# A change to a kernel

A Trainium2 kernel in raw Bass. Each change is traced through the code before it is run; then its result is given, and at the end why.

## The inputs

From the reference program:

~~~python
D_MODEL = 1024
BATCH = 1
SEQ = 256
DEPTH = 2
CHUNK = 64
PLE_DIM = 256
EPS = 1e-6
NEG_INF = -1e30
RET_HEADS = 4
RET_QK_DIM = 64
RET_V_DIM = 128
RET_ROPE_THETA = 10000.0
CA_HEADS = 8
CA_HEAD_DIM = 64
CA_BACK_CHUNKS = 8
CA_MAX_REL = 128
SW_Q_HEADS = 16
SW_KV_HEADS = 2
SW_HEAD_DIM = 64
SW_WINDOW = 128
SW_BACK_CHUNKS = SW_WINDOW // CHUNK - 1
ROPE_THETA = 500000.0
ROPE_DIM = SW_HEAD_DIM // 4
MOE_GROUPS = 4
MOE_EXPERTS_PER_GROUP = 4
MOE_TOP_K = 2
MOE_D_FF = 512
N_EVEN = (DEPTH + 1) // 2
N_ODD = DEPTH // 2
EVEN_IN_WIDTH = 2 * RET_HEADS * RET_QK_DIM + 2 * RET_HEADS * RET_V_DIM + 3 * CA_HEADS * CA_HEAD_DIM
EVEN_MIX_WIDTH = RET_HEADS * RET_V_DIM + CA_HEADS * CA_HEAD_DIM
ODD_IN_WIDTH = (SW_Q_HEADS + 2 * SW_KV_HEADS) * SW_HEAD_DIM
ODD_MIX_WIDTH = SW_Q_HEADS * SW_HEAD_DIM
kernel_name = "hybrid_streaming_retention_chunkattn_swa_hmoe"
~~~

The reference program's inputs, by name, type and shape:

~~~text
x: float32 [1, 256, 1024]
p: float32 [2, 1, 256, 256]
norm_mix: float32 [2, 1024]
norm_ffn: float32 [2, 1024]
norm_ple: float32 [2, 1024]
final_norm: float32 [1024]
even_w_in: float32 [1, 1024, 3072]
even_ret_gn: float32 [1, 512]
even_rel_bias: float32 [1, 8, 257]
even_w_out: float32 [1, 1024, 1024]
odd_w_qkv: float32 [1, 1024, 1280]
odd_b_qkv: float32 [1, 1280]
odd_sinks: float32 [1, 16]
odd_w_out: float32 [1, 1024, 1024]
odd_b_out: float32 [1, 1024]
moe_w_group: float32 [2, 1024, 4]
moe_b_group: float32 [2, 4]
moe_w_router: float32 [2, 1024, 4, 4]
moe_b_router: float32 [2, 4, 4]
moe_w_gate: float32 [2, 4, 4, 1024, 512]
moe_w_up: float32 [2, 4, 4, 1024, 512]
moe_w_down: float32 [2, 4, 4, 512, 1024]
ple_w_proj: float32 [2, 256, 1024]
ple_w_gate: float32 [2, 1024, 1024]
~~~

## The kernel

This version passes the check below. Parts that the changes do not touch are left out, as marked.

~~~python
from contextlib import ExitStack
import numpy as np
import concourse.bass as bass
from concourse import mybir
F32 = mybir.dt.float32
F32R = mybir.dt.float32r
I32 = mybir.dt.int32
ALU = mybir.AluOpType
ACT = mybir.ActivationFunctionType
AX = mybir.AxisListType
P = 128
D = 1024
KD = D // P
SEQ = 256
TT = SEQ // P
# ... lines 16 to 19 left out
CH = 8
HD = 64
SH, SKV = 16, 2
ROT = 16
MAXREL = 128
REL_W = 3 * P - 1
G, E = 4, 4
NE = G * E
FF = 512
KF = FF // P
PD = 256
BLK = 64
SLOTS = 2 * SEQ
LAST = SLOTS - BLK
MAXOV = 8
NSLOT = 9
UN = 4096
U_IN, U_OUT0 = 0, 9
U_MOE0 = 12
U_GATE0, U_HALVES0, U_QKV, U_OUT1 = 60, 62, 63, 65
# ... lines 40 to 47 stand in the diff
    slot, before, landed, second = {}, {}, {}, {}
    last, firsts, seconds = {}, [0] * NSLOT, [0] * NSLOT
    def place(n, s):
        slot[n], before[n] = s, last.get(s)
        last[s] = n
        firsts[s] += 32 if n in (U_OUT1, U_OUT1 + 1) else 16
        landed[n] = firsts[s]
        if any(u0 <= n < u0 + 3 * NE for u0 in (U_MOE0, U_MOE1)):
            seconds[s] += 16
            second[n] = seconds[s]
    for n in range(6):
# ... lines 59 to 67 stand in the diff
SLOT, BEFORE, LANDED, SECOND = place_units()
C_ID, C_LOW, C_ONE, C_M0, C_LESS = 0, 128, 256, 384, 512
C_COSR, C_SINR, C_COSO, C_SINO, C_REV, C_PM = 528, 656, 784, 816, 848, 852
C_N = 853
# ... lines 72 to 81 left out
        half = dim // 2
# ... lines 83 to 108 left out
def odd_group(n):
    t, j = divmod(n, 4)
    par, g = divmod(j, SKV)
    return t, g, [8 * g + par + 2 * i for i in range(4)]
OV_STEPS = {"products": ["gate_up", "turned", "y", "scattered"],
            "copies": ["rows", "tanh", "y_out"],
            "vectors": ["spread", "gates", "ag", "act", "first_onehots", "onehots", "hidden", "y_low"]}
def ov_count(b, step):
    name = next(n for n in OV_STEPS if step in OV_STEPS[n])
# ... lines 118 to 123 stand in the diff
          odd_w_qkv, odd_b_qkv, odd_sinks, odd_w_out, odd_b_out, moe_w_group, moe_b_group, moe_w_router,
          moe_b_router, moe_w_gate, moe_w_up, moe_w_down, ple_w_proj, ple_w_gate, const, decay, flip, out, rel_rows):
# ... lines 126 to 128 left out
    with ExitStack() as ctx:
        def sb(name, shape, dt=F32):
            return ctx.enter_context(nc.sbuf_tensor(name, shape, dt))
        named = {}
        def sem(name):
            if name not in named:
                named[name] = ctx.enter_context(nc.semaphore(name))
            return named[name]
        W = sb("weights", [P, NSLOT, UN])
        H = sb("residual", [P, TT, D])
        XB = sb("normalised", [P, 2 * TT * D])
        C = sb("constants", [P, C_N])
# ... lines 141 to 145 left out
        ST = sb("norm_stats", [P, 7, 6])
        NSK = sb("minus_sinks", [P, SH])[:, :]
        HALF = sb("minus_half", [P, 8])
        RT = sb("router_temps", [P, 480])
        TBL = sb("block_table", [1, 17 + 2 * MAXOV], I32)
        with nc.sbuf_tensor("arena", [P, 7936], F32) as AR:
            pass
        with nc.sbuf_tensor("rows_split", [P, 2, TT, D], F32R) as HL:
            pass
# ... lines 155 to 178 stand in the diff
        B = [ctx.enter_context(nc.psum_tensor(f"bank{n}", [P, 512], F32)) for n in range(8)]
        XT = XB[:, TT * D:2 * TT * D].rearrange("p (k s) -> p k s", k=KD)
        ident = C[:, C_ID:C_ID + P]
        def ar(a, b):
            return AR[:, a:b]
        SCR = W[:, 6:8, :].rearrange("p n u -> p (n u)")
# ... lines 185 to 195 left out
        REL = AR[0:CH, 7168:7168 + 768]
# ... lines 197 to 200 left out
        SC0 = [SCR[:, 3072 + 512 * n:3584 + 512 * n] for n in range(2)]
        PT0 = [SCR[:, 4096 + 512 * n:4608 + 512 * n] for n in range(2)]
# ... lines 203 to 209 left out
        HR0 = RT[:, 180:182]
# ... lines 211 to 224 left out
        IOTA = XB[:, 2048:2048 + SLOTS]
# ... lines 226 to 235 stand in the diff
        OUTB = ar(5120, 7168).rearrange("p (t n) -> p t n", t=TT)
        def rstd(kn, t):
            return ST[:, kn, 4 + t:5 + t]
        def tok(t):
            return slice(t * P, (t + 1) * P)
# ... lines 241 to 244 left out
        def unit(n):
            return W[:, SLOT[n], :]
# ... lines 247 to 268 left out
        def ov_sem(l, name):
            return sem(f"ov{l}_{name}")
# ... lines 271 to 275 left out
        def _(sp):
# ... lines 277 to 288 left out
            def rows(n, w, a):
                put(n, unit(n).rearrange("p (k n) -> p k n", k=KD), w[:, a:a + 512].rearrange("(k p) n -> p k n", p=P))
# ... lines 291 to 296 left out
            def load(srcs, e, m, dst, done):
                s = srcs[m][e]
                if m < 2:
                    sp.dma_start(dst, s.rearrange("(p k) f -> p (k f)", p=P)).then_inc(done, 16)
# ... lines 301 to 303 left out
            def experts(l, u0):
                srcs = (wg_d, wu_d, wd_d)
                def load_half(e, m, n, half, done):
# ... lines 307 to 311 left out
                    sp.dma_start(dst, src).then_inc(done, 16)
                def half_reusable(n, half):
# ... lines 314 to 319 left out
                    else:
# ... lines 321 to 326 stand in the diff
                        half_reusable(n, half)
                        load_half(e, 2, n, half, (landed, second_landed)[half](n)[0])
                def load_part(e, m, half):
                    n = u0 + 3 * e + m
                    half_reusable(n, half)
                    load_half(e, m, n, half, (landed, second_landed)[half](n)[0])
                for e in range(NE):
                    if e == 3:
                        load_part(3, 0, 0)
                        load_part(3, 0, 1)
                        sp.wait_ge(sem("side_copied"), 4 * l + 2)
                        sp.dma_start(side_product[l, :, 0, :], XB[:, 0:D]).then_inc(sem("side_first_stored"), 16)
                        sp.wait_ge(sem("side_copied"), 4 * l + 4)
# ... lines 340 to 351 stand in the diff
                                load_part(e, m, half)
                        if e == 1 + l:
                            sp.wait_ge(*((sem("ret_out"), 2), (sem("pv1_ready"), 8))[l])
                            for k in range(2):
                                sp.dma_start(WPL[k], ple_w_proj[l, k * P:(k + 1) * P, :]).then_inc(sem("side_weights_landed"), 16)
# ... lines 357 to 359 left out
                sp.wait_ge(sem("table_ready"), 2 * l + 2)
                novf = sp.value_load(TBL[0:1, 16:17], min_val=0, max_val=MAXOV - 1)
                with sp.If(novf > 0):
                    sp.wait_ge(sem("y_ready"), NE * (l + 1))
                    sp.wait_ge(sem("gate_up_ready"), NE * (l + 1))
                    sp.wait_ge(ov_sem(l, "used"), 1)
                    with sp.Fori(0, novf) as b:
                        e = sp.value_load(TBL[0:1, bass.ds(b + (17 + MAXOV), 1)], min_val=0, max_val=NE - 1)
                        sp.wait_ge(ov_sem(l, "used"), b + 1)
                        for m in range(3):
                            load(srcs, e + l * NE, m, W[:, m, :], ov_sem(l, "landed"))
                    sp.wait_ge(sem("moe_ready"), 2 * l + 2)
            sp.dma_start(H[:, 0, :], x[0, 0:P, :]).then_inc(sem("x0_landed"), 16)
            order = [0, 512, 1536, 2048, 2560, 1024]
            for quarter in range(4):
                if quarter == 2:
                    sp.dma_start(H[:, 1, :], x[0, P:SEQ, :]).then_inc(sem("x1_landed"), 16)
# ... lines 377 to 391 left out
                sp.wait_ge(sem("side_second_stored"), 32 * (l + 1))
# ... lines 393 to 408 left out
        def _(pool):
            pool.iota(PT0[0][:, 0:P], [[1, P]], base=0, channel_multiplier=-1,
                      allow_small_or_imprecise_dtypes=True).then_inc(sem("half_set"), 1)
# ... lines 412 to 441 left out
            def experts(l):
# ... lines 443 to 453 stand in the diff
                else:
# ... lines 455 to 470 left out
        def _(pe):
            def transposes(kn, t, banks):
                if kn == 0:
                    pe.wait_ge(sem(f"x{t}_landed"), 16)
                else:
                    pe.wait_ge(sem("h_updates"), h_done(kn - 1, t))
# ... lines 477 to 574 left out
                pe.wait_ge(sem("mix0T_by_act"), t + 1)
# ... lines 576 to 584 stand in the diff
            first_quarter(0)
            first_quarter(1)
# ... lines 587 to 649 left out
            def experts(l, u0):
# ... lines 651 to 657 left out
                def side_turned():
# ... lines 659 to 700 left out
                def gathered(group, t):
# ... lines 702 to 705 left out
                    for k in range(4 * group, 4 * group + 4):
# ... lines 707 to 711 left out
                        if t == 1:
                            mm.then_inc(sem("rows_ready"), 1)
                def spread():
                    pe.wait_ge(sem("gates_ready"), l + 1)
                    pe.wait_ge(sem("rows_by_act"), 4 * (l + 1))
                    pe.wait_ge(sem("rows_by_dve"), 4 * (l + 1))
# ... lines 718 to 722 left out
                def gate_up(bank, rows, slots, second, halves, parts=(0, 1)):
                    for k in range(4 * parts[0], 4 * parts[-1] + 4):
                        if k == KD // 2:
                            second()
                        for j in range(2):
                            a = k * FF + j * (FF // 2)
                            mm = pe.matmul(bank[j * BLK:(j + 1) * BLK, :].rearrange("p (m f) -> p m f", m=2), rows[:, k, :],
                                           W[:, slots, a:a + FF // 2], start=(k == 0), stop=(k == KD - 1))
                        if k == KD // 2 - 1 and halves is not None:
                            mm.then_inc(halves, 1)
                    return mm
                def turned_back():
# ... lines 735 to 759 stand in the diff
                    s, w = landed(n)
                    pe.wait_ge(s, w)
                def wait_second(*ns):
                    for n in ns:
                        s, w = second_landed(n)
                        pe.wait_ge(s, w)
                def second_half(e, n):
# ... lines 767 to 772 stand in the diff
                    if e == 1:
                        pe.wait_ge(sem("srow_copied"), l + 1)
                    pe.wait_ge(sem("act_ready"), v)
                    if v >= 2:
                        pe.wait_ge(sem("actt_ready"), v - 1)
                    turned_back().then_inc(sem("act_turned"), 1)
# ... lines 779 to 786 stand in the diff
                    if 2 <= e < NE:
                        pe.wait_ge(sem("xe_ready"), v(1))
                        pe.wait_ge(sem("act_ready"), v(-1))
                        n = u0 + 3 * e
# ... lines 791 to 796 left out
                    if 2 <= e < NE - 1:
# ... lines 798 to 813 stand in the diff
                    n = u0 + 3 * e
# ... lines 815 to 818 left out
                def other_rows(e):
                    n = u0 + 3 * e
                    pe.wait_ge(sem("xe_ready"), NE * l + e + 1)
                    gate_up(B[gu_bank(e)], XE[:, e], pair(n), lambda: wait_second(n, n + 1), None, (1,))\
                        .then_inc(sem("gate_up_ready"), 1)
# ... lines 824 to 829 stand in the diff
                other_rows(0)
# ... lines 831 to 836 left out
                with pe.If(novf > 0):
                    pe.wait_ge(sem("ys_low_ready"), NE * (l + 1))
                    pe.drain().then_inc(ov_sem(l, "used"), 1)
                    with pe.Fori(0, novf) as b:
                        pe.wait_ge(ov_sem(l, "landed"), b * 48 + 48)
                        ov_wait(pe, l, b, "rows")
                        gate_up(B[4], XO, slice(0, 2), lambda: None, None).then_inc(ov_sem(l, "products"), 1)
                        ov_wait(pe, l, b, "act")
# ... lines 845 to 859 stand in the diff
                    pe.wait_ge(sem("xT_by_act" if half else "xT_by_dve"), 2 * kn + t + 1)
# ... lines 861 to 989 left out
        def _(act):
            def squares(kn, t):
                if kn == 0:
                    act.wait_ge(sem(f"x{t}_landed"), 16)
                else:
                    act.wait_ge(sem("h_updates"), h_done(kn - 1, t))
                if 2 * kn + t > 0:
                    act.wait_ge(sem("squares_ready"), 2 * kn + t)
                act.activation(JUNK, H[:, t, :], ACT.Square, accum_out=ST[:, kn, t:t + 1]).then_inc(sem("squares_ready"), 1)
            def xt_evac(kn, t, bank):
                act.wait_ge(sem("hT_ready"), 2 * (2 * kn + t) + 2)
                for kk in range(4):
                    i = act.activation(XT[:, 4 + kk, tok(t)], B[bank][:, tok(kk)], ACT.Copy, scale=NW[:, kn, 4 + kk:5 + kk])
                i.then_inc(sem("xT_by_act"), 1)
            def copy(dst, src):
# ... lines 1005 to 1016 stand in the diff
            dst = {0: STG[0], 1: RVV, 2: STG[1], 3: STG[0], 4: AV}
# ... lines 1018 to 1034 left out
            def pt_evac0(g):
                act.wait_ge(sem("pt0_ready"), g + 1)
                if g >= 2:
                    act.wait_ge(sem("pv0_ready"), g - 1)
# ... lines 1039 to 1045 stand in the diff
                copy(XT[:, 4:8, tok(t)], quad(B[2 * t])).then_inc(sem("mix0T_by_act"), 1)
            in_evac(0)
            in_evac(1)
            act.wait_ge(sem("rqk_turned"), 2)
            copy(RT4[:, 2:4, :].rearrange("p c s -> p (c s)"), B[5][:, :]).then_inc(sem("rqkT_by_act"), 1)
# ... lines 1051 to 1053 left out
            copy(AQT[:, 2:4, :].rearrange("p c s -> p (c s)"), B[5][:, :]).then_inc(sem("aqkT_by_act"), 1)
            act.wait_ge(sem("aqk_turned"), 4)
            copy(AKT[:, 2:4, :].rearrange("p c s -> p (c s)"), B[5][:, :]).then_inc(sem("aqkT_by_act"), 1)
# ... lines 1057 to 1073 left out
            def experts(l, u0):
                kn = 3 * l + 1
                for t in range(TT):
# ... lines 1077 to 1080 left out
                    act.activation(HSP[0][:, t, :], H[:, t, :], ACT.Copy, scale=rstd(kn, t)).then_inc(sem("hs_high"), 1)
                    if t == 0:
                        act.wait_ge(sem("pT_ready"), l + 1)
                        copy(PINT.rearrange("p k s -> p (k s)"), B[1][:, :]).then_inc(sem("pT_copied"), 1)
                for t in range(TT):
                    for half in range(2):
                        act.wait_ge(sem("side_ready"), 4 * l + 2 * t + half + 1)
                        copy(SIDE[t][half], B[4 + 2 * t + half][:, :]).then_inc(sem("side_copied"), 1)
                def rows(e, off=None, part=slice(0, KD), done="xe_ready"):
                    if off is None:
                        off = act.value_load(TBL[0:1, e:e + 1], min_val=0, max_val=LAST)
# ... lines 1092 to 1097 stand in the diff
                act.wait_ge(sem("table_ready"), 2 * l + 1)
                offs = [act.value_load(TBL[0:1, e:e + 1], min_val=0, max_val=LAST) for e in range(2)]
                act.wait_ge(sem("side_first_stored"), 16 * (l + 1))
                for half in range(2):
                    rows_evac(4 * half)
                    rows_evac(4 * half + 2)
                    act.wait_ge(sem("rows_by_act"), 4 * l + 2 * half + 2)
                    act.wait_ge(sem("rows_by_dve"), 4 * l + 2 * half + 2)
                    for e in range(2):
                        rows(e, offs[e], slice(4 * half, 4 * half + 4), ("xe_first", "xe_ready")[half])
                    if half == 0:
                        act.wait_ge(sem("g_below_max"), l + 1)
# ... lines 1110 to 1115 stand in the diff
                def step(e):
                    v = NE * l + e
                    if e < NE:
# ... lines 1119 to 1121 left out
                        act.activation(TH, B[gu_bank(e)][:, 0:256], ACT.Tanh, scale=0.5).then_inc(sem("th_ready"), 1)
                    if e < NE - 2:
                        rows(e + 2)
                    if 1 <= e <= NE:
                        act.wait_ge(sem("y_ready"), v)
# ... lines 1127 to 1132 stand in the diff
                novf = act.value_load(TBL[0:1, 16:17], min_val=0, max_val=MAXOV - 1)
                with act.If(novf > 0):
                    act.wait_ge(sem("sc_done"), (NE - 1) * (l + 1))
                    with act.Fori(0, novf) as b:
                        off = act.value_load(TBL[0:1, bass.ds(b + 17, 1)], min_val=0, max_val=LAST)
                        act.wait_ge(ov_sem(l, "used"), b + 1)
                        copy(XO, XS[:, :, bass.ds(off, BLK)]).then_inc(ov_sem(l, "copies"), 1)
                        ov_wait(act, l, b, "gate_up")
                        act.activation(TH, B[4][:, 0:256], ACT.Tanh, scale=0.5).then_inc(ov_sem(l, "copies"), 1)
                        ov_wait(act, l, b, "y")
                        copy(YS[:, 0, :], B[7][:, :]).then_inc(ov_sem(l, "copies"), 1)
# ... lines 1144 to 1147 left out
            def gate_tanh(l, t, half):
# ... lines 1149 to 1212 left out
            for c, bank in enumerate((gate_bank(1, 1), 5)):
# ... lines 1214 to 1216 left out
                act.wait_ge(sem("h_updates"), h_done(5, 1) + c)
# ... lines 1218 to 1225 left out
            act.dma_start(out[0, tok(1), 0:512], OUTB[:, 1, 0:512]).then_inc(sem("stored"), 16)
        @block.vector
        def _(dve):
            steps = [0]
            def then(ins):
                steps[0] += 1
                ins.then_inc(sem("dve_steps"), 1)
                dve.wait_ge(sem("dve_steps"), steps[0])
# ... lines 1234 to 1238 left out
            def xt_evac(kn, t, bank):
                dve.wait_ge(sem("hT_ready"), 2 * (2 * kn + t) + 1)
                dve.tensor_tensor(XT[:, 0:4, tok(t)], quad(B[bank]), NW[:, kn, 0:4].unsqueeze(2).to_broadcast([P, 4, P]),
                                  ALU.mult).then_inc(sem("xT_by_dve"), 1)
# ... lines 1243 to 1262 stand in the diff
                if u == 3:
# ... lines 1264 to 1370 left out
            def experts(l, u0):
# ... lines 1372 to 1396 left out
                CNT, NBK, CI, NI, OFF = (RT[:, 308 + 16 * n:324 + 16 * n] for n in range(5))
                S1, S2 = t3(404, 1), t3(406, 1)
                OC, OFW = RT[:, 408:424], RT[:, 424:440]
                OVE, OVR, OVO, OVW, OC2 = (RT[:, 440 + 8 * n:448 + 8 * n] for n in range(5))
# ... lines 1401 to 1425 left out
                picked(100, 2.0, ALU.is_lt).then_inc(sem("chosen"), 1)
# ... lines 1427 to 1432 left out
                then(dve.tensor_tensor(OFF, CI, CNT, ALU.subtract))
                dve.wait_ge(sem("ranks_ready"), l + 1)
                then(dve.tensor_tensor(SLT, B[1][:, 0:32].rearrange("p (t e) -> p t e", t=TT),
                                       OFF.unsqueeze(1).to_broadcast([P, TT, NE]), ALU.add))
                dve.tensor_tensor(ORD, O1, SLT, ALU.mult)
# ... lines 1438 to 1444 stand in the diff
                                             op0=ALU.is_equal, op1=ALU.add).then_inc(sem("onehots_ready"), 1)
                one = slice(0, 1)
                then(dve.tensor_scalar(OFW, OFF, float(LAST), None, ALU.min))
                dve.tensor_copy(TBL[0:1, 0:NE], OFW[one]).then_inc(sem("table_ready"), 1)
                rows_low(1, 4, KD)
                def rows_evac(k):
                    dve.wait_ge(sem("rows_ready"), 8 * l + k + 1)
                    dve.tensor_scalar(XS[:, k, :], B[k][:, :], NW[:, kn, k:k + 1], None, ALU.mult).then_inc(sem("rows_by_dve"), 1)
# ... lines 1453 to 1456 left out
                dve.tensor_tensor(GB, LG, wide(GX, 4), ALU.subtract).then_inc(sem("g_below_max"), 1)
# ... lines 1458 to 1461 left out
                dve.tensor_tensor(SEC, M2, M1, ALU.subtract).then_inc(sem("second_below_first"), 1)
# ... lines 1463 to 1478 left out
                def hidden_turned(par, done):
# ... lines 1480 to 1501 left out
                dve.wait_ge(sem("side_second_stored"), 32 * (l + 1))
# ... lines 1503 to 1505 left out
                def step(e):
                    v = NE * l + e
                    if 2 <= e < NE:
                        dve.wait_ge(sem("ys_ready"), v - 1)
                        low_part(B[7], e % 2, sem("ys_low_ready"))
                    if 1 <= e <= NE:
                        dve.wait_ge(sem("act_turned"), v)
                        if v >= 3:
                            dve.wait_ge(sem("y_ready"), v - 2)
                        hidden_turned((e - 1) % 2, sem("actt_ready"))
# ... lines 1516 to 1518 left out
                    if e < NE:
# ... lines 1520 to 1524 left out
                        hidden_rows(e % 2, gu, sem("act_ready"))
                        if e >= 2:
                            dve.wait_ge(sem("sc_done"), (NE - 1) * l + e - 1)
                        onehots(e % 2, OC[:, e:e + 1], sem("pt2_ready"))
                    if 1 <= e < NE - 1:
                        dve.wait_ge(sem("pt2_ready"), v + 1)
# ... lines 1531 to 1537 stand in the diff
                    then(dve.scalar_tensor_tensor(out=NBK, in0=CNT, scalar=float(n * BLK), in1=NBK,
# ... lines 1539 to 1557 stand in the diff
                dve.tensor_copy(TBL[0:1, 17:17 + MAXOV], OVW[one])
                dve.tensor_copy(TBL[0:1, 17 + MAXOV:17 + 2 * MAXOV], OVE[one]).then_inc(sem("table_ready"), 1)
                row_slots(OC2, OVW, OVO, OVR, OVO, OVR)
                for e in range(6, NE + 1):
                    step(e)
                for e in (NE - 2, NE - 1):
                    dve.wait_ge(sem("ys_ready"), NE * l + e + 1)
                    low_part(B[7 if e < NE - 1 else 4], e % 2, sem("ys_low_ready"))
                dve.wait_ge(sem("table_ready"), 2 * l + 2)
                novf = dve.value_load(TBL[0:1, 16:17], min_val=0, max_val=MAXOV - 1)
                with dve.If(novf > 0):
                    dve.wait_ge(sem("sc_done"), (NE - 1) * (l + 1))
                    with dve.Fori(0, novf) as b:
                        vector = lambda step: (ov_sem(l, "vectors"), ov_count(b, step)[1])
                        slot_gates(0, OC2[:, bass.ds(b, 1)], vector("spread"), vector("gates"))
                        ov_wait(dve, l, b, "tanh")
                        dve.scalar_tensor_tensor(out=AG, in0=TH, scalar=1.0, in1=B[4][:, 0:256], op0=ALU.add, op1=ALU.mult)\
                            .then_inc(ov_sem(l, "vectors"), 1)
                        ov_wait(dve, l, b, "ag")
                        hidden_rows(0, B[4], ov_sem(l, "vectors"))
                        onehots(0, OC2[:, bass.ds(b, 1)], ov_sem(l, "vectors"), vector("first_onehots"))
                        ov_wait(dve, l, b, "turned")
                        hidden_turned(0, ov_sem(l, "vectors"))
                        ov_wait(dve, l, b, "onehots")
                        ov_wait(dve, l, b, "y_out")
# ... lines 1583 to 1594 stand in the diff
            def side(l):
                return unit((U_HALVES0, U_HALVES1)[l])[:, 0:TT * D].rearrange("p (t n) -> p t n", t=TT)
            def update(l, t, half):
                c = slice(half * 512, (half + 1) * 512)
# ... lines 1599 to 1603 left out
                dve.scalar_tensor_tensor(out=H[:, t, c], in0=THG[:, t, c], scalar=0.5, in1=H[:, t, c],
                                         op0=ALU.mult, op1=ALU.add).then_inc(sem("h_updates"), 1)
# ... lines 1606 to 1614 left out
            def qkv_add(t, m):
                bank, width = ((4, 5, 0), (6, 7, 1))[t][m], (512, 512, 256)[m]
# ... lines 1617 to 1716 left out
            dve.wait_ge(sem("h_updates"), h_done(3, 0) - 1)
# ... lines 1718 to 1742 left out
                                         op0=ALU.mult, op1=ALU.add).then_inc(sem("h_updates"), 1)
                if c == 0:
                    dve.wait_ge(sem("h_updates"), h_done(5, 1))
# ... lines 1746 to 1752 left out
            dve.wait_ge(sem("h_updates"), h_done(5, 1) + 1)
# ... lines 1754 to 1775 left out
~~~

## The check

Each version is built for the chip and then run in the instruction-level simulator with its race detector on. The run must end, and the outputs must be finite and agree with the reference within bounds. A version can fail by a data race, a semaphore race, a deadlock, NaN or inf, wrong values, a read of memory that it has not written, or a refusal by the build. The simulator fills memory that was never written with NaN and refuses most reads of bytes that still belong to an earlier tile.

## Change 1, to the kernel above

~~~diff
--- before.py
+++ after.py
@@ -40,8 +40,9 @@
 U_MOE1 = 69
 U_GATE1, U_HALVES1 = 117, 119
 SCRATCH = (6, 7, 8)
-MOE_SLOTS = ((2, 3, 4, 5, 6, 7, 8, 0, 1), (3, 4, 5, 6, 0, 7, 8, 1, 2))
-BETWEEN_SLOTS, END_SLOTS = (5, 6, 0, 7, 8, 1, 2), (6, 0, 7)
+MOE_SLOTS = (2, 3, 4, 5, 6, 7, 8, 0, 1)
+BETWEEN_SLOTS, END_SLOTS = (4, 5, 6, 7, 8, 0, 1), (4, 5, 6)
+OUTSIDE = (U_MOE0 + 8, U_MOE1 + 8)
 def expert_units(u0):
     return [u0, u0 + 1] + [u0 + n for e in range(1, NE) for n in (3 * e, 3 * e + 1, 3 * e - 1)] + [u0 + 3 * NE - 1]
 def place_units():
@@ -59,9 +60,9 @@
         place(n, n)
     for n in range(2):
         place(U_OUT0 + n, n)
-    for l, (u0, after, slots) in enumerate(((U_MOE0, U_GATE0, BETWEEN_SLOTS), (U_MOE1, U_GATE1, END_SLOTS))):
-        for q, n in enumerate(expert_units(u0)):
-            place(n, MOE_SLOTS[l][q % NSLOT])
+    for u0, after, slots in ((U_MOE0, U_GATE0, BETWEEN_SLOTS), (U_MOE1, U_GATE1, END_SLOTS)):
+        for q, n in enumerate(n for n in expert_units(u0) if n not in OUTSIDE):
+            place(n, MOE_SLOTS[q % NSLOT])
         for n, s in enumerate(slots):
             place(after + n, s)
     return slot, before, landed, second
@@ -118,6 +119,8 @@
     return name, b * len(OV_STEPS[name]) + (OV_STEPS[name].index(step) + 1)
 def gu_bank(e):
     return e if e < 2 else 4 + e % 2
+def sum_bank(t, half):
+    return 2 * (1 - t) + half
 def gate_bank(t, half):
     return (4, 0)[t] + half
 def build(nc, x, p, norm_mix, norm_ffn, norm_ple, final_norm, even_w_in, even_ret_gn, even_rel_bias, even_w_out,
@@ -155,24 +158,23 @@
         SROW = sb("token_slots", [P, 2, SEQ])[:, :, :]
         WROW = sb("token_gates", [P, 2, SEQ])[:, :, :]
         YS = sb("expert_outputs", [P, 2, FF], F32R)
-        GRIDS = sb("block_grids", [P, 4, 128])
         ACTO = sb("hidden_turned_odd", [P, KF, BLK])[:, :, :]
-        sb("hidden_turned_rest", [P, KF, BLK])
+        ACTT = (sb("hidden_turned", [P, KF, BLK])[:, :, :], ACTO)
         SPREAD = sb("spread_gates", [P, 2 * SEQ])[:, :]
         PTMP = SPREAD[:, 0:SEQ]
-        sb("rows_split_rest", [P, 512])
+        PT2 = sb("scatter_onehots", [P, 2, SEQ], F32R)
+        TH, US = (sb(name, [P, 256])[:, :] for name in ("gate_tanh", "hidden"))
+        AG = C[:, C_COSR:C_COSR + 256]
         PHT = sb("gather_onehots", [P, TT, SLOTS], F32R)
         with nc.sbuf_tensor("ple_weights_first", [P, D], F32) as WP0:
             pass
         XE = sb("expert_rows", [P, 2, KD, BLK])
         XO = XE[:, 0, :, :]
-        PT2 = sb("scatter_onehots", [P, 2, SEQ], F32R)
-        sb("side_turned", [P, 2 * SEQ])
+        XD = sb("weights_rest", [P, 2 * D])
+        WP1 = XD[:, D:2 * D]
         GATES = sb("slot_gates", [P, 2])
-        with nc.sbuf_tensor("ple_weights_second", [P, D], F32) as WP1:
-            pass
-        ACTT = (sb("hidden_turned", [P, KF, BLK])[:, :, :], ACTO)
-        TH, AG, US = (sb(name, [P, 256])[:, :] for name in ("gate_tanh", "gate_silu", "hidden"))
+        ZERO = sb("zero_column", [P, 1], F32R)
+        IOTA16 = RT[:, 0:NE]
         LASTSQ, FIRSTSQ = RT[:, 0:1], RT[:, 1:2]
         SM = RT[:, 80:144].rearrange("p (n h) -> p n h", n=4)
         ES = RT[:, 144:176].rearrange("p (t h) -> p t h", t=TT)
@@ -226,10 +228,10 @@
         TMP = XB[:, 2560:3584].rearrange("p (t s) -> p t s", t=TT)
         PH = PHT[:, :, :]
         HSP = [HL[:, part] for part in range(2)]
-        GRID = [GRIDS[:, n, :] for n in range(4)]
+        GRID = [SPREAD[:, n * 128:(n + 1) * 128] for n in range(2)]
         PINT = ar(6656, 7168).rearrange("p (k s) -> p k s", k=2)
         PIN = ar(6144, 6656).rearrange("p (t n) -> p t n", t=TT)
-        WPL = (WP0[:, :], WP1[:, :])
+        WPL = (WP0[:, :], WP1)
         SIDE = ((XB[:, 0:512], XB[:, 512:1024]), (ar(6144, 6656), XB[:, 3584:4096]))
         THG = ar(0, 2048).rearrange("p (t n) -> p t n", t=TT)
         FW = ar(4096, 5120)
@@ -321,6 +323,9 @@
                         l0, e0, m0 = before[0]
                         done = ("y_halves", "y_ready") if m0 == 2 else ("gate_up_halves", "gate_up_ready")
                         sp.wait_ge(sem(done[half]), NE * l0 + e0 + 1)
+                def outside(f):
+                    s = srcs[2][l * NE + 2][256 * (f // 2):256 * (f // 2) + 256, :].rearrange("(p c) d -> p c d", c=2)
+                    sp.dma_start(H[:, f - 2, :], s[:, f - 2, :]).then_inc(sem("down2_rest_landed"), 16)
                 def load_down(e):
                     n = u0 + 3 * e + 2
                     for half in range(2):
@@ -340,12 +345,24 @@
                         for half in range(2):
                             sp.dma_start(side_product[l, :, 1, 512 * half:512 * half + 512], SIDE[1][half])\
                                 .then_inc(sem("side_second_stored"), 16)
+                        sp.wait_ge(sem("side_second_stored"), 32 * (l + 1))
+                        sp.dma_start(XD[:, :], srcs[2][l * NE + 2][0:256, :].rearrange("(p c) d -> p (c d)", c=2))\
+                            .then_inc(sem("down2_landed"), 16)
+                        sp.wait_ge(sem("seeded"), 4 * l + 2)
+                        outside(2)
                         for half in range(2):
                             load_part(3, 1, half)
-                            load_part(2, 2, half)
                             load_part(4, 0, half)
                             load_part(4, 1, half)
                         load_down(3)
+                    elif e == 5:
+                        load_part(5, 0, 0)
+                        load_part(5, 0, 1)
+                        sp.wait_ge(sem("seeded"), 4 * l + 4)
+                        outside(3)
+                        load_part(5, 1, 0)
+                        load_part(5, 1, 1)
+                        load_down(4)
                     elif e != 4:
                         for half in range(2):
                             for m in range(2):
@@ -443,11 +460,8 @@
                 pool.wait_ge(sem("logits_ready"), l + 1)
                 pool.iota(IOTA, [[1, SLOTS]], base=0, channel_multiplier=0,
                           allow_small_or_imprecise_dtypes=True).then_inc(sem("iota_ready"), 1)
-                pool.wait_ge(sem("rows_ready"), 8 * (l + 1))
-                pool.iota(GRID[0], [[1, MAXOV], [0, NE]], base=0, channel_multiplier=0,
-                          allow_small_or_imprecise_dtypes=True).then_inc(sem("grids_ready"), 1)
-                pool.iota(GRID[1], [[0, MAXOV], [1, NE]], base=0, channel_multiplier=0,
-                          allow_small_or_imprecise_dtypes=True).then_inc(sem("grids_ready"), 1)
+                pool.iota(IOTA16, [[1, NE]], base=0, channel_multiplier=0,
+                          allow_small_or_imprecise_dtypes=True).then_inc(sem("iota_ready"), 1)
                 pool.wait_ge(sem("moe_ready"), 2 * (l + 1))
                 if l == 0:
                     pool.dma_start(BQ, bcast(odd_b_qkv)).then_inc(sem("row_landed"), 16)
@@ -576,9 +590,9 @@
             def unread_zeros(n):
                 for _ in range(n):
                     pe.matmul(B[7][:, 0:P], SC0[0][:, 0:P], SC0[0][:, 0:P], start=True, stop=True)
-            pe.wait_ge(sem("zeros_set"), 1)
+            pe.wait_ge(sem("start_set"), 1)
             unread_zeros(9)
-            pe.wait_ge(sem("zeros_set"), 2)
+            pe.wait_ge(sem("start_set"), 2)
             transposes(0, 0, (4, 5))
             unread_zeros(2)
             pe.wait_ge(sem("xT_by_dve"), 1)
@@ -735,25 +749,35 @@
                     for c in range(2):
                         mm = pe.transpose(B[6][:, c * P:(c + 1) * P], US[:, c:2 * P:2], ident)
                     return mm
-                def down(bank, hid, wd, second, halves):
+                def down(bank, hid, rows, second, halves):
                     for f in range(KF):
                         if f == KF // 2:
                             second()
                         for half in range(2):
                             mm = pe.matmul(bank[half * BLK:(half + 1) * BLK, :], hid[:, 2 * (f % 2) + f // 2, :],
-                                           wd[:, f, half * 512:(half + 1) * 512], start=(f == 0), stop=(f == KF - 1))
+                                           rows(f)[:, half * 512:(half + 1) * 512], start=(f == 0), stop=(f == KF - 1))
                         if f == KF // 2 - 1 and halves is not None:
                             mm.then_inc(halves, 1)
                     return mm
-                def scatter(par, start, t, stop=False, ready=None):
+                def open_sums(t):
+                    for half in range(2):
+                        r = slice(64 * half, 64 * half + 64)
+                        mm = pe.matmul(B[sum_bank(t, half)][:, :], ZERO[r, 0:1].to_broadcast([64, P]), ZERO[r, 0:1].to_broadcast([64, 512]),
+                                       start=True, stop=False)
+                    mm.then_inc(sem("sums_open"), 1)
+                def scatter(par, t, stop=False, ready=None):
                     for part in range(2):
                         if ready is not None:
                             pe.wait_ge(sem(ready[part]), NE * (l + 1))
                         for half in range(2):
                             r = slice(half * BLK, (half + 1) * BLK)
-                            mm = pe.matmul(B[2 * t + half][:, :], PT2[r, par, tok(t)], (YS, PHT)[part][r, par, :],
-                                           start=start and part == 0, stop=stop and part == 1)
+                            mm = pe.matmul(B[sum_bank(t, half)][:, :], PT2[r, par, tok(t)], (YS, PHT)[part][r, par, :],
+                                           start=False, stop=stop and part == 1)
                     return mm
+                def down_rows(n):
+                    if n in OUTSIDE:
+                        return lambda f: XD[:, f * D:(f + 1) * D] if f < 2 else H[:, f - 2, :]
+                    return lambda f: unit(n)[:, f * D:(f + 1) * D]
                 def pair(n):
                     return slice(SLOT[n], SLOT[n + 1] + 1, SLOT[n + 1] - SLOT[n])
                 def wait_unit(n):
@@ -767,6 +791,9 @@
                     if e == NE - 1:
                         turned(e)
                         scattered(e)
+                    if e == 2:
+                        pe.wait_ge(sem("act_ready"), NE * l + 2)
+                        open_sums(1)
                     wait_second(n, n + 1)
                 def turned(e):
                     v = NE * l + e
@@ -779,8 +806,10 @@
                 def scattered(e):
                     pe.wait_ge(sem("pt2_ready"), NE * l + e - 1)
                     pe.wait_ge(sem("ys_low_ready"), NE * l + e - 1)
-                    scatter(e % 2, e == 2, 0)
-                    scatter(e % 2, e == 2, 1).then_inc(sem("sc_done"), 1)
+                    if e == 2:
+                        pe.wait_ge(sem("seeded"), 4 * (l + 1))
+                    scatter(e % 2, 0)
+                    scatter(e % 2, 1).then_inc(sem("sc_done"), 1)
                 def step(e):
                     def v(after=0):
                         return NE * l + e + after
@@ -798,16 +827,21 @@
                         scattered(e)
                     if e >= 1:
                         n = u0 + 3 * (e - 1) + 2
-                        wait_unit(n)
+                        if n in OUTSIDE:
+                            pe.wait_ge(sem("down2_landed"), 16 * (l + 1))
+                        else:
+                            wait_unit(n)
                         pe.wait_ge(sem("actt_ready"), v())
                         if v() >= 2 and e < NE:
                             pe.wait_ge(sem("ys_low_ready"), v(-1))
                         def second():
                             if e == NE - 1:
                                 turned(NE)
-                            wait_second(n)
-                        down(B[7 if e < NE else 4], ACTT[(e - 1) % 2], unit(n).rearrange("p (k d) -> p k d", k=KF), second,
-                             sem("y_halves")).then_inc(sem("y_ready"), 1)
+                            if n in OUTSIDE:
+                                pe.wait_ge(sem("down2_rest_landed"), 32 * (l + 1))
+                            else:
+                                wait_second(n)
+                        down(B[7 if e < NE else 4], ACTT[(e - 1) % 2], down_rows(n), second, sem("y_halves")).then_inc(sem("y_ready"), 1)
                     if e == NE:
                         scattered(e)
                 def first_rows(e):
@@ -824,6 +858,11 @@
                 gathered(0, 0)
                 gathered(0, 1)
                 gathered(1, 0)
+                if l == 0:
+                    pe.wait_ge(sem("start_set"), 6)
+                pe.wait_ge(sem("rows_by_act"), 4 * l + 2)
+                pe.wait_ge(sem("rows_by_dve"), 4 * l + 2)
+                open_sums(0)
                 first_rows(0)
                 gathered(1, 1)
                 first_rows(1)
@@ -845,15 +884,15 @@
                         pe.matmul(B[7][:, :], PT2[:, 1, 0:P], YS[:, 1, :], start=True, stop=True)
                         turned_back().then_inc(ov_sem(l, "products"), 1)
                         ov_wait(pe, l, b, "hidden")
-                        down(B[7], ACTT[0], W[:, 2, :].rearrange("p (k d) -> p k d", k=KF), lambda: None, None).then_inc(ov_sem(l, "products"), 1)
+                        down(B[7], ACTT[0], lambda f: W[:, 2, f * D:(f + 1) * D], lambda: None, None).then_inc(ov_sem(l, "products"), 1)
                         ov_wait(pe, l, b, "y_low")
                         ov_wait(pe, l, b, "onehots")
-                        scatter(0, False, 0)
-                        scatter(0, False, 1).then_inc(ov_sem(l, "products"), 1)
+                        scatter(0, 0)
+                        scatter(0, 1).then_inc(ov_sem(l, "products"), 1)
                         pe.drain().then_inc(ov_sem(l, "used"), 1)
                 pe.wait_ge(sem("pt2_ready"), NE * (l + 1))
                 for t in range(TT):
-                    scatter(1, False, t, stop=True, ready=("ys_ready", "ys_low_ready")).then_inc(sem("moe_ready"), 1)
+                    scatter(1, t, stop=True, ready=("ys_ready", "ys_low_ready")).then_inc(sem("moe_ready"), 1)
             def ple(l, gate, halves):
                 kn = 3 * l + 2
                 def gate_part(n, t, half):
@@ -1005,12 +1044,12 @@
                 return act.activation(dst, src, ACT.Copy)
             act.dma_start(NW[:, 0, :], norm_mix[0].rearrange("(p k) -> p k", p=P)).then_inc(sem("first_norm_landed"), 16)
             act.dma_start(REL[:, 0:257], even_rel_bias[0]).then_inc(sem("rel_moved"), 16)
-            act.wait_ge(sem("zeros_set"), 1)
+            act.wait_ge(sem("start_set"), 1)
             copy(SC0[1][:, 0:1], SC0[0][:, 0:1])
             act.wait_ge(sem("first_norm_landed"), 16)
             xt_evac(0, 0, 5)
             squares(0, 0)
-            act.wait_ge(sem("rel_reversed"), 2)
+            act.wait_ge(sem("start_set"), 4)
             act.dma_start(rel_rows, REL[:, 384:384 + REL_W]).then_inc(sem("rel_moved"), 16)
             xt_evac(0, 1, 7)
             squares(0, 1)
@@ -1039,7 +1078,7 @@
                 copy(PT0[g % 2][:, :], B[probs_bank(g)][:, :]).then_inc(sem("pt0_copied"), 1)
             def rg_tanh(t):
                 act.wait_ge(sem("in_ready"), 10 + t + 1)
-                act.wait_ge(sem("rstd_halved"), 1)
+                act.wait_ge(sem("start_set"), 5)
                 act.activation(THR[:, t, :], B[2 + t][:, :], ACT.Tanh, scale=HR0[:, t:t + 1]).then_inc(sem("rg_tanh"), 1)
             def mix_evac0(t):
                 act.wait_ge(sem("mix0_turned"), t + 1)
@@ -1092,6 +1131,10 @@
                     if NE * l + e >= 2:
                         act.wait_ge(sem("gate_up_ready"), NE * l + e - 1)
                     copy(XE[:, e % 2, part], XS[:, part, bass.ds(off, BLK)]).then_inc(sem(done), 1)
+                def seed(t):
+                    act.wait_ge(sem("sums_open"), 2 * l + t + 1)
+                    for half in range(2):
+                        copy(B[sum_bank(t, half)][:, :], H[:, t, half * 512:(half + 1) * 512]).then_inc(sem("seeded"), 1)
                 def rows_evac(k):
                     act.wait_ge(sem("rows_ready"), 8 * l + k + 1)
                     act.activation(XS[:, k, :], B[k][:, :], ACT.Copy, scale=NW[:, kn, k:k + 1]).then_inc(sem("rows_by_act"), 1)
@@ -1110,6 +1153,7 @@
                         act.activation(RT[:, 20:28], RT[:, 20:28], ACT.Exp).then_inc(sem("g_exp"), 1)
                         act.wait_ge(sem("second_below_first"), l + 1)
                         act.activation(RT[:, 84:86], RT[:, 84:86], ACT.Exp).then_inc(sem("second_exp"), 1)
+                        seed(0)
                 act.wait_ge(sem("srow_ready"), l + 1)
                 copy(SROW.rearrange("p c s -> p (c s)"), B[6][:, :])
                 act.activation(WROW.rearrange("p c s -> p (c s)"), B[7][:, :], ACT.Copy, scale=0.5).then_inc(sem("srow_copied"), 1)
@@ -1127,6 +1171,8 @@
                         if e >= 3:
                             act.wait_ge(sem("sc_done"), (NE - 1) * l + e - 2)
                         copy(YS[:, (e - 1) % 2, :], B[7 if e < NE else 4][:, :]).then_inc(sem("ys_ready"), 1)
+                    if e == 1:
+                        seed(1)
                 for e in range(NE + 1):
                     step(e)
                 act.wait_ge(sem("table_ready"), 2 * l + 2)
@@ -1243,20 +1289,23 @@
             def add_rows(t, half, bank):
                 hh = H[:, t, half * 512:(half + 1) * 512]
                 dve.tensor_tensor(hh, hh, B[bank][:, :], ALU.add).then_inc(sem("h_updates"), 1)
-            dve.memset(SC0[0][:, 0:P], 0.0).then_inc(sem("zeros_set"), 1)
+            def summed_rows(t, half):
+                dve.tensor_copy(H[:, t, half * 512:(half + 1) * 512], B[sum_bank(t, half)][:, :]).then_inc(sem("h_updates"), 1)
+            dve.memset(SC0[0][:, 0:P], 0.0).then_inc(sem("start_set"), 1)
             dve.wait_ge(sem("half_set"), 1)
-            dve.tensor_scalar(ident, PT0[0][:, 0:P], 0.0, None, ALU.is_equal).then_inc(sem("zeros_set"), 1)
+            dve.tensor_scalar(ident, PT0[0][:, 0:P], 0.0, None, ALU.is_equal).then_inc(sem("start_set"), 1)
             dve.wait_ge(sem("first_norm_landed"), 16)
             for t in range(TT):
                 xt_evac(0, t, 4 + 2 * t)
                 if t == 0:
                     dve.wait_ge(sem("rel_moved"), 16)
-                    dve.tensor_copy(REL[:, 384 + 127:384 + REL_W], REL[:, 256:0:-1]).then_inc(sem("rel_reversed"), 1)
-                    dve.tensor_copy(REL[:, 384:384 + 127], REL[:, 256:257].to_broadcast([CH, 127])).then_inc(sem("rel_reversed"), 1)
+                    dve.tensor_copy(REL[:, 384 + 127:384 + REL_W], REL[:, 256:0:-1]).then_inc(sem("start_set"), 1)
+                    dve.tensor_copy(REL[:, 384:384 + 127], REL[:, 256:257].to_broadcast([CH, 127])).then_inc(sem("start_set"), 1)
                 mean_square(0, t)
             dve.wait_ge(sem("const_landed"), 16)
             dve.wait_ge(sem("rstd_ready"), 2)
-            dve.tensor_scalar(HR0, ST[:, 0, 4:6], 0.5, None, ALU.mult).then_inc(sem("rstd_halved"), 1)
+            dve.tensor_scalar(HR0, ST[:, 0, 4:6], 0.5, None, ALU.mult).then_inc(sem("start_set"), 1)
+            dve.tensor_scalar(ZERO[:, :], C[:, C_ONE:C_ONE + 1], 0.0, None, ALU.mult).then_inc(sem("start_set"), 1)
             dst = {0: STG[0], 1: RVV, 2: STG[1], 3: STG[0], 4: AV}
             def in_evac(u):
                 dve.wait_ge(sem("in_ready"), 2 * u + 1)
@@ -1438,7 +1487,7 @@
                 then(dve.tensor_tensor(SLT2, O2, SLT, ALU.mult))
                 dve.tensor_reduce(S1, ORD, AX.X, ALU.add)
                 then(dve.tensor_reduce(S2, SLT2, AX.X, ALU.add))
-                dve.wait_ge(sem("iota_ready"), l + 1)
+                dve.wait_ge(sem("iota_ready"), 2 * (l + 1))
                 for t in range(TT):
                     then(dve.tensor_scalar(TMP[:, t, :], IOTA, S2[:, t, :], None, ALU.is_equal))
                     dve.scalar_tensor_tensor(out=PH[:, t, :], in0=IOTA, scalar=S1[:, t, :], in1=TMP[:, t, :],
@@ -1531,7 +1580,9 @@
                         slot_gates((e + 1) % 2, OC[:, e + 1:e + 2])
                 for e in range(6):
                     step(e)
-                g3 = [g.rearrange("p (b e) -> p b e", b=MAXOV) for g in GRID]
+                blocks = IOTA16[:, 0:MAXOV].unsqueeze(2).to_broadcast([P, MAXOV, NE])
+                experts = IOTA16.unsqueeze(1).to_broadcast([P, MAXOV, NE])
+                valid, grid = (g.rearrange("p (b e) -> p b e", b=MAXOV) for g in GRID)
                 wide_e = lambda a: a.unsqueeze(1).to_broadcast([P, MAXOV, NE])
                 then(dve.tensor_scalar(NBK, CNT, float(BLK), None, ALU.is_gt))
                 for n in range(2, SEQ // BLK):
@@ -1539,19 +1590,18 @@
                                                   op0=ALU.is_gt, op1=ALU.add))
                 then(dve.tensor_tensor_scan(NI, ones, NBK, 0.0, ALU.mult, ALU.add))
                 then(dve.tensor_tensor(NBK, NI, NBK, ALU.subtract))
-                dve.wait_ge(sem("grids_ready"), 2 * (l + 1))
-                then(dve.tensor_tensor(g3[2], g3[0], wide_e(NBK), ALU.is_ge))
-                then(dve.tensor_tensor(g3[3], g3[0], wide_e(NI), ALU.is_lt))
-                then(dve.tensor_tensor(g3[2], g3[2], g3[3], ALU.mult))
-                then(dve.tensor_tensor(g3[3], g3[2], g3[1], ALU.mult))
-                then(dve.tensor_reduce(OVE, g3[3], AX.X, ALU.add))
-                then(dve.tensor_tensor(g3[3], g3[2], wide_e(CI), ALU.mult))
-                then(dve.tensor_reduce(OVR, g3[3], AX.X, ALU.add))
-                then(dve.tensor_tensor(g3[3], g3[0], wide_e(NBK), ALU.subtract))
-                then(dve.scalar_tensor_tensor(out=g3[3], in0=g3[3], scalar=float(BLK), in1=wide_e(OFF),
+                then(dve.tensor_tensor(valid, blocks, wide_e(NBK), ALU.is_ge))
+                then(dve.tensor_tensor(grid, blocks, wide_e(NI), ALU.is_lt))
+                then(dve.tensor_tensor(valid, valid, grid, ALU.mult))
+                then(dve.tensor_tensor(grid, valid, experts, ALU.mult))
+                then(dve.tensor_reduce(OVE, grid, AX.X, ALU.add))
+                then(dve.tensor_tensor(grid, valid, wide_e(CI), ALU.mult))
+                then(dve.tensor_reduce(OVR, grid, AX.X, ALU.add))
+                then(dve.tensor_tensor(grid, blocks, wide_e(NBK), ALU.subtract))
+                then(dve.scalar_tensor_tensor(out=grid, in0=grid, scalar=float(BLK), in1=wide_e(OFF),
                                               op0=ALU.mult, op1=ALU.add))
-                then(dve.tensor_tensor(g3[3], g3[3], g3[2], ALU.mult))
-                then(dve.tensor_reduce(OVO, g3[3], AX.X, ALU.add))
+                then(dve.tensor_tensor(grid, grid, valid, ALU.mult))
+                then(dve.tensor_reduce(OVO, grid, AX.X, ALU.add))
                 then(dve.tensor_scalar(OVO, OVO, float(BLK), None, ALU.add))
                 then(dve.tensor_scalar(OVW, OVO, float(LAST), None, ALU.min))
                 dve.tensor_copy(TBL[0:1, 16:17], NI[one, NE - 1:NE])
@@ -1583,12 +1633,12 @@
                         low_part(B[7], 0, ov_sem(l, "vectors"))
                 kn = 3 * l + 2
                 dve.wait_ge(sem("moe_ready"), 2 * l + 1)
-                add_rows(0, 0, 0)
-                add_rows(0, 1, 1)
+                summed_rows(0, 0)
+                summed_rows(0, 1)
                 dve.wait_ge(sem("moe_ready"), 2 * l + 2)
-                add_rows(1, 0, 2)
+                summed_rows(1, 0)
                 xt_evac(kn, 0, gate_bank(0, 0))
-                add_rows(1, 1, 3)
+                summed_rows(1, 1)
                 mean_square(kn, 0)
                 xt_evac(kn, 1, gate_bank(1, 0))
                 mean_square(kn, 1)
~~~

### Trace

1. Hunks in order.
- Slot tables: one `MOE_SLOTS`, new `BETWEEN_SLOTS` and `END_SLOTS`, `OUTSIDE` = units 20 and 77 (down weights of expert 2).
- `place_units` skips `OUTSIDE`.
- `sum_bank(t, half)`: t=0 gives banks 2,3; t=1 gives banks 0,1.
- SBUF: `GRIDS` removed, `XD` [P,2048] added, `WP1` = upper half of `XD`, `AG` moved into `C[:, 528:784]`, `ZERO` F32R, `IOTA16` = `RT[:, 0:16]`, allocations reordered.
- `GRID` now in `SPREAD[:, 0:256]`.
- SP: `outside(f)` loads into `H[:, f-2, :]`; a load into `XD`; semaphores `down2_landed`, `down2_rest_landed`, `seeded`.
- Pool: second iota, `iota_ready`; `grids_ready` and the `rows_ready` wait removed.
- `zeros_set`, `rel_reversed`, `rstd_halved` merged into `start_set`.
- PE: `down(rows)`, `open_sums`, `scatter` always `start=False`, `down_rows`.
- ACT: `seed(t)` copies `H` into the sum banks.
- DVE: `summed_rows`, the `ZERO` write, grid arithmetic from broadcasts.

2. Slots. `expert_units` has 2+45+1 = 48 units; 47 are placed. The last has q=46, 46%9=1, slot 3. The three before it take slots 2, 1, 0. `BETWEEN_SLOTS` starts at 4 and continues the rotation through 4,5,6,7,8,0,1; layer 1 starts again at slot 2. Order: 12,13 in slots 2,3; 15,16,14 in 4,5,6; 18,19,17 in 7,8,0; 21,22 in 1,2; 24,25,23 in 3,4,5; 27,28,26 in 6,7,8; 30,31,29 in 0,1,2.

3. Does `pair(n)` ever get a negative step? It would need a gate in slot 8 and its up in slot 0. Gates sit at q=0,2,5,8; q=8 is slot 1 and q=9 is slot 2. After the skip, gates sit at q=10,13,16,..., with q%9 in {1,4,7}, slots 3, 6, 0, and ups in 4, 7, 1. Every step is +1. `U_OUT1` (65, 66) now lands in slots 0, 1 and `U_QKV` (63, 64) in 7, 8; their consumers are left out.

4. Can the SP order deadlock? At e=3, `load_part(3,0)` reuses slot 1 (out0 unit). `seeded >= 4l+2` needs `seed(0)`, which needs `sums_open` from `open_sums(0)`, which needs only `rows_by_act/dve >= 4l+2`. Those increments precede `seed(0)` on ACT. Unit 22 reuses slot 2 (gate of expert 0), released by PE before step 2. At e=5, `seeded >= 4l+4` needs `seed(1)`, at the end of ACT `step(1)`, after `open_sums(1)` in `second_half(2)`. That needs expert 2's weights, loaded at e=2. Before it, `load_part(5,0)` takes slot 6, last held by unit 14 (down 0, `y_ready` 1, PE step 1). `load_down(3)` takes slot 5 after unit 16. PE `step(3)` waits `down2_rest_landed >= 32(l+1)`, and both increments need nothing later than PE step 2. ACT `step(1)` issues `rows(3)` after `gate_up_ready` 2 and waits `y_ready` 1; PE step 2 waits `xe_ready` 3, given in ACT step 0. No cycle shows.

5. `start_set`. DVE increments: memset 1, ident 2, two REL copies 3 and 4, `HR0` 5, `ZERO` 6. The waits are 1, 2, 4, 5, 6 and match those positions. All increments come from one queue, which the Trainium skill (PSUM — Partial Sum Buffer) calls strict FIFO, so each value has one meaning. `ZERO` is written after `const_landed` and read after the wait for 6.

6. Accumulation bits. `open_sums` with `start=True` writes all 128 partitions and 512 columns with zeros, setting the bits. ACT then overwrites the data with `H`; engine writes leave bits alone, and later matmuls without start add where the bit is set, by the same skill page. So a scatter adds onto `H`, provided no start matmul touches the bank in between. Banks 2,3: `gathered(0, ·)` wrote them earlier and `rows_by_* >= 4l+2` covers evacuations k=0..3. Banks 0,1 serve `gu_bank(0)`, `gu_bank(1)`; `open_sums(1)` waits `act_ready >= 16l+2`, after `hidden_rows(1)`, which follows the reads of both banks. From e=2 on `gu_bank` is 4 or 5. The two `open_sums` matmuls use different row tiles and different banks, so they do not collide. `scattered(2)` waits `seeded >= 4(l+1)`.

7. Is `H` overwritten too early? `outside(2)` writes `H[:,0,:]` after `seeded >= 4l+2`, so both seed reads are complete. Earlier readers of `H` (router transposes, `HSP` high and low parts) feed the gathers, which precede `rows_ready`, then `rows_by_*`, then `sums_open`. For t=0, `gathered(0,0)` and `gathered(1,0)` both precede `open_sums(0)` on PE, so all `HSP` parts of tile 0 are consumed. For t=1, `rows_low(1, 4, KD)` on DVE precedes `act_ready`, which precedes `open_sums(1)`. `summed_rows` rewrites `H` after `moe_ready`, later on PE than the `down` of expert 2.

8. Layout of the outside weights. `XD[p, c*1024+d]` = w[2p+c] for rows 0..255, f=c. For f=2,3, `256*(f//2)` = 256 and `s[:, f-2, :]` is row 256+2p+(f-2). `hid[:, 2*(f%2)+f//2]` with transposes of `US[:, c:256:2]` gives the same interleave by 2 within halves of 256. `load_half`'s source is left out. `down2_rest_landed` is waited only at the full 32.

9. `XD` aliases `WP1`. The `XD` load follows `side_copied >= 4l+4` and `side_second_stored`, so the side matmuls reading `WPL[1]` are done. In layer 1 the `WPL` load waits `pv1_ready >= 8`, far after layer 0's `down` of expert 2.

10. `AG` over `C[:, 528:784]`: this is exactly `C_COSR` and `C_SINR`, used by layer 0's retention. `C_COSO` starts at 784 and stays intact. The retention rotary reads are on DVE or upstream of `h_updates`, before the first `AG` write.

11. `IOTA16` = `RT[:, 0:16]`, written by Pool right after `logits_ready >= l+1`, with the `rows_ready` wait gone. Does the router use those columns after the logits? Printed uses are `RT[:, 20:28]`, `84:86`, 100, 308 onward; `LG` is [P,2,4], 8 columns, and is read by `GB = LG - GX` late in the DVE stream. If `LG` lay in columns 0..15, the iota would race with it. Its definition is left out. `LASTSQ`, `FIRSTSQ` in columns 0,1 belong to the last norm; the layer 1 iota completes before DVE passes `iota_ready >= 4`. Two iotas share `iota_ready`, waited only at 2(l+1), the full count.

12. `GRID` over `SPREAD[:, 0:256]`, which is also `PTMP`. The grid work runs on DVE between `step(5)` and `step(6)`. Its first write follows several `then` self-waits, each completing after earlier DVE work, and its last read (`tensor_reduce(OVO...)`) is wrapped in `then`. `slot_gates` and `onehots` bodies are left out; in the overflow loop "spread" is a step of each call, which marks the buffer as per-call scratch.

13. Space. Removed, per partition: `GRIDS` 2048, hidden rest 1024, rows rest 2048, side 2048, `AG` 1024, released `WP1` 4096 = 12288 bytes. Added: `XD` 8192 and `ZERO` 4 plus padding. The total shrinks. `AR`, `HL`, `WP0` are released at once and overlap later tensors, so order matters. `HL` spans 16384 bytes: `SROW` 2048, `WROW` 2048, `YS` 4096, `ACTO` 1024, `ACTT` 1024, `SPREAD` 2048, `PT2` 2048, `TH` and `US` 2048 sum to 16384, so `PHT` starts at the same offset as before. These tensors are written only in `experts`, after the gathers. `WP0` (4096) is overlaid by `XE` (4096) as before; `XD` follows clear of it.

14. Operand legality. `ZERO` F32R with zero-step broadcasts as both matmul operands, output on 128 partitions from partition 0, K=64 at rows 0 and 64; the Trainium skill does not say whether a zero-step stationary operand is refused. The ACT copy into PSUM is fp32, a legal 4-byte write.

15. Weighing. No certain fault appears in the printed lines. Possible ones, in order met: a refusal of the broadcast matmul, a race on `RT[:, 0:16]`, an alias under `HL`. The riskiest printed access is the DMA into `H`, closed by `sp.wait_ge(sem("seeded"), 4 * l + 2)` and `4 * l + 4`. The forecast is a pass.

Verdict before the run: it passes the check (chance of passing: 62 in 100).

### Result

The version passed the check. It also gave the right result on a Trainium2 chip.

## Why change 1 passed

A near version read memory that it had not written, or went out of bounds:

~~~text
RuntimeError: Attempt to read data for sbuf tensor rows_split (id: 21) accessed memory that's potentially conflicting with
  - token_slots (line 134, 
~~~

From that version to this one:

~~~diff
--- before.py
+++ after.py
@@ -763,5 +763,5 @@
                     for half in range(2):
                         r = slice(64 * half, 64 * half + 64)
-                        mm = pe.matmul(B[sum_bank(t, half)][:, :], ZERO[r, 0:1].to_broadcast([64, P]), HSP[0][r, 0, 0:512],
+                        mm = pe.matmul(B[sum_bank(t, half)][:, :], ZERO[r, 0:1].to_broadcast([64, P]), ZERO[r, 0:1].to_broadcast([64, 512]),
                                        start=True, stop=False)
                     mm.then_inc(sem("sums_open"), 1)
~~~

The zero matmuls in `open_sums` only exist to set the accumulate bits, but their moving operand is still a real SBUF read. `HL` (`rows_split`) is released at once (`with ... as HL: pass`), so the next tensors take its bytes. `HSP[0][r, 0, 0:512]` is its first 512 × 4 = 2048 bytes, the size of `SROW` (`token_slots`, 2 × 256 × 4).

`open_sums(1)` waits `act_ready >= NE * l + 2`. DVE gives that in `step(1)` after `act_turned`, and `turned(1)` waits `srow_copied`. So ACT's `copy(SROW...)` has always landed first, and the near version reads `token_slots` bytes under the name `rows_split`. The message names both tensors but not the instruction. The one line that differs is the matmul in `open_sums`, and of its two calls it is `open_sums(1)` that the printed waits place after the write of `SROW`.

The deciding rule is the simulator's, shown by the message: most reads under one tensor's name of bytes another tensor now holds are refused, this matmul's among them. The gathers, whose operands are left out, finish before `SROW` is written: ACT passes `rows_by_act` and `rows_by_dve` at `4 * l + 4` before that copy.

This version reads `ZERO[r, 0:1].to_broadcast([64, 512])`, a tensor of its own, written by DVE and covered by `pe.wait_ge(sem("start_set"), 6)`. On a chip the near version would multiply finite values by zero, likely harmless; not run.

The trace in hindsight. Steps 5 to 7 decided it: `ZERO` written before its read, bits set before seeding, `H` reloaded after `seeded`. No step linked the `ZERO` moving operand to the `HL` overlap.

The byte count in step 13 is false, though its overlay sums hold: "= 12288 bytes ... The total shrinks". The released `WP1` was overlaid by later tensors, so 8192 bytes go and 8192 + 4 come; the total grows slightly. Step 4 is wrong that `open_sums(0)` "needs only" the two `rows_by` counts: in layer 0 it also waits `start_set >= 6`, which DVE gives before the experts, so no cycle follows. Step 9 missed that `XD` likely overlays the arena's `SIDE[1][0]`, covered by the `side_second_stored` wait.

Steps 3, 8, 10, 11 and 12 rested on left-out lines; "`LG` is [P,2,4]" was a guess. The build accepted the broadcast operands, the chip result was right, and the simulator reported no race on `RT[:, 0:16]`.

To carry over. When a change adds a matmul whose product is meant to be zero, check that each operand still owns its bytes at every call site. For most reads in the simulator, a view of a tensor released at once and overlaid by later allocations is readable under its name only while no overlaying tensor holds its bytes.
